# A change to a kernel

A Trainium2 kernel in Tile. Each change is traced through the code before it is run; then its result is given, and at the end why.

## The inputs

From the reference program:

~~~python
D_MODEL = 2048
BATCH = 1
SEQ = 256
DEPTH = 1
CONV_WIDTH = D_MODEL
CONV_K = 3
HEAD_DIM = 128
DILATED_PATTERNS = ((128, 1), (512, 4), (2048, 16))
N_GROUPS = 3
HEADS_PER_GROUP = 8
N_HEADS = N_GROUPS * HEADS_PER_GROUP
ATTN_WIDTH = N_HEADS * HEAD_DIM
ATTN_OUT_WIDTH = HEADS_PER_GROUP * HEAD_DIM
ROT_DIM = HEAD_DIM // 4
ROPE_THETA = 500000.0
BLOCK = 128
D_FF = 5632
FFN_CONV_K = 3
EPS = 1e-6
IN_COLS = 3 * CONV_WIDTH + 3 * ATTN_WIDTH + 2 * D_MODEL
kernel_name = "hybrid_shortconv_dilated_attn_convffn"
_drawn_inputs = setup_inputs
def setup_inputs(seed: int = 0) -> dict:
    key = jax.random.key(seed)
    ks = jax.random.split(key, 16)
    f32 = jnp.float32
    def normal(k, shape, fan_in):
        return jax.random.normal(k, shape, f32) * (fan_in ** -0.5)
    def gain(k, shape):
        return 1.0 + 0.01 * jax.random.normal(k, shape, f32)
    x = jax.random.normal(ks[0], (BATCH, SEQ, D_MODEL), f32)
    offset = jax.random.randint(ks[1], (BATCH, 1), 0, 1024, dtype=jnp.int32)
    positions = offset + jnp.arange(SEQ, dtype=jnp.int32)[None, :]
    return {
        "x": x,
        "positions": positions,
        "mix_norm": gain(ks[2], (DEPTH, D_MODEL)),
        "w_in": normal(ks[3], (DEPTH, D_MODEL, IN_COLS), D_MODEL),
        "conv_mix_w": normal(ks[4], (DEPTH, CONV_K, CONV_WIDTH), CONV_K),
        "w_conv_out": normal(ks[5], (DEPTH, CONV_WIDTH, D_MODEL), CONV_WIDTH),
        "q_norm": gain(ks[6], (DEPTH, HEAD_DIM)),
        "k_norm": gain(ks[7], (DEPTH, HEAD_DIM)),
        "w_attn_out": normal(ks[8], (DEPTH, ATTN_OUT_WIDTH, D_MODEL), ATTN_OUT_WIDTH),
        "w_merge_out": normal(ks[9], (DEPTH, D_MODEL, D_MODEL), D_MODEL),
        "ffn_norm": gain(ks[10], (DEPTH, D_MODEL)),
        "w_up": normal(ks[11], (DEPTH, D_MODEL, 2 * D_FF), D_MODEL),
        "ffn_conv_w": normal(ks[12], (DEPTH, FFN_CONV_K, 2 * D_FF), FFN_CONV_K),
        "w_down": normal(ks[13], (DEPTH, D_FF, D_MODEL), D_FF),
    }
def setup_inputs(seed=0):
    import zlib
    import numpy as np
    out = dict(_drawn_inputs(seed))
    spreads = {}
    factors = {'mix_norm': 5.826, 'q_norm': 8.0, 'k_norm': 8.0, 'ffn_norm': 8.0}
    for name, (base, spread) in spreads.items():
        noise = np.random.default_rng([zlib.crc32(name.encode()), seed]).standard_normal(out[name].shape)
        drawn = base * np.exp(spread * noise) if base else spread * noise
        out[name] = __import__('jax').numpy.asarray(drawn.astype(out[name].dtype))
    for name, factor in factors.items():
        out[name] = (out[name] * factor).astype(out[name].dtype)
    return out
~~~

## The kernel

This version passes the check below.

~~~python
import math
from contextlib import ExitStack
import numpy as np
import concourse.bass as bass
import concourse.tile as tile
from concourse import mybir
from concourse.masks import make_identity
from concourse._compat import with_exitstack
F32 = mybir.dt.float32
F32R = mybir.dt.float32r
I32 = mybir.dt.int32
AF = mybir.ActivationFunctionType
ALU = mybir.AluOpType
AX = mybir.AxisListType
P = 128
D = 2048
S = 256
NT = S // P
KT = D // P
HD = 128
SLOTS = 8
GROUPS = 3
DILATIONS = (1, 4, 16)
SPAN = 128
ATTN_W = GROUPS * SLOTS * HD
FF = 5632
CW = 512
FW = 256
NF = FW // P
ROT = 32
HALF_ROT = 16
THETA = 500000.0
EPS = 1e-6
SCALE = HD ** -0.5
NEG = -3.0e38
COL_CB, COL_CC, COL_CX = 0, D, 2 * D
COL_Q = 3 * D
COL_K = COL_Q + ATTN_W
COL_V = COL_K + ATTN_W
COL_GC = COL_V + ATTN_W
COL_GA = COL_GC + D
K4_BUFS = 24
K2_BUFS = 18
RAW_BUFS = 6
WARM = 7
SPLIT_BUFS = 3
LOAD_AHEAD = 8
SPLIT_AHEAD = 2
def _round_bits(v, bits):
    m, e = math.frexp(v)
    return math.ldexp(round(m * 2 ** bits), e - bits)
@with_exitstack
def hybrid_block(ctx: ExitStack, tc: tile.TileContext, x, positions, mix_norm, w_in, conv_mix_w,
                 w_conv_out, q_norm, k_norm, w_attn_out, w_merge_out, ffn_norm, w_up, ffn_conv_w,
                 w_down, out):
    nc = tc.nc
    PS = bass.MemoryType.PSUM
    cpool = ctx.enter_context(tc.tile_pool(name="consts", bufs=1))
    wpool = ctx.enter_context(tc.tile_pool(name="weights", bufs=1))
    kpool = ctx.enter_context(tc.tile_pool(name="work", bufs=K4_BUFS))
    spool = ctx.enter_context(tc.tile_pool(name="small", bufs=2))
    ps_mm = ctx.enter_context(tc.tile_pool(name="ps_mm", bufs=2, space=PS))
    ps_sc = ctx.enter_context(tc.tile_pool(name="ps_sc", bufs=1, space=PS))
    ps_one = ctx.enter_context(tc.tile_pool(name="ps_one", bufs=2, space=PS))
    def k4(name, dtype=F32):
        return kpool.tile([P, 4 * S], dtype, tag="k4", name=name)
    def k2(name, dtype=F32):
        return kpool.tile([P, 2 * S], dtype, tag="k2", name=name, bufs=K2_BUFS)
    def bank(name):
        return ps_one.tile([P, 512], F32, tag="one", name=name)
    chunks = []
    raws, splits = {}, {}
    issued = {"load": 0, "split": 0}
    def load_to(n):
        while issued["load"] < min(n, len(chunks)):
            i = issued["load"]
            w, r0, kc, c0, cw = chunks[i]
            raws[i] = wpool.tile([P, kc, cw], F32, tag="raw", name="raw", bufs=RAW_BUFS)
            nc.sync.dma_start(raws[i], w[r0:r0 + kc * P, c0:c0 + cw].rearrange("(k p) n -> p k n", p=P))
            issued["load"] += 1
    def split_to(n):
        while issued["split"] < min(n, len(chunks)):
            i = issued["split"]
            load_to(i + 1)
            raw = raws.pop(i)
            hi = wpool.tile(list(raw.shape), F32R, tag="whi", name="whi", bufs=SPLIT_BUFS)
            lo = wpool.tile(list(raw.shape), F32R, tag="wlo", name="wlo", bufs=SPLIT_BUFS)
            last["act"] = nc.scalar.activation(hi, raw, AF.Copy)
            last["dve"] = nc.vector.tensor_tensor(lo, raw, hi.bitcast(F32), op=ALU.subtract)
            splits[i] = (hi, lo)
            issued["split"] += 1
    last = {}
    side = []
    def after(n, fn):
        cur["n"] += 1
        side.append((cur["chunk"] + n, cur["n"], fn))
    cur = {"chunk": 0, "n": 0}
    def pump():
        while True:
            due = sorted(t for t in side if t[0] <= cur["chunk"])
            if not due:
                return
            side.remove(due[0])
            due[0][2]()
    def behind(fn):
        def run():
            with tc.issue_after(last["act"].ins), tc.issue_after(last["dve"].ins):
                fn()
        return run
    def flush_side():
        while side:
            t = min(side)
            side.remove(t)
            t[2]()
    blocks, steps = [], []
    def block(w, c0, r0, kts, mode, src, evac, name, kc=None):
        full, cw = (4, FW) if mode == "F" else (2, CW)
        kc = kc or full
        b = {"kts": kts, "mode": mode, "src": src, "evac": evac, "name": name}
        blocks.append(b)
        for k in range(0, kts, kc):
            steps.append((b, k, kc))
            chunks.append((w, r0 + k * P, kc, c0, cw))
    def interleave(n):
        half = n // 2
        for seq in (steps, chunks):
            head = seq[:n]
            seq[:n] = [head[i // 2 + (i % 2) * half] for i in range(n)]
    def run_blocks():
        for i, (b, k, kc) in enumerate(steps):
            kts, src = b["kts"], b["src"]
            if k == 0:
                b["ps"] = ps_mm.tile([P, 2, 512], F32, tag="mm", name="ps_" + b["name"])
            ps = b["ps"]
            cur["chunk"] = i
            pump()
            load_to(i + LOAD_AHEAD)
            split_to(i + SPLIT_AHEAD)
            hi, lo = splits.pop(i)
            end = k + kc >= kts
            order = [(j, m) for j in range(kc) for m in range(2)]
            if end and b is blocks[-1]:
                order.sort(key=lambda jm: jm[1])
            for j, m in order:
                kt = k + j
                xs = src(kt)
                first, last = kt == 0, kt == kts - 1
                if b["mode"] == "F":
                    w_ = slice(m * P, (m + 1) * P)
                    nc.tensor.matmul(ps[:, m, :], hi[:, j, w_], xs, start=first, stop=False)
                    nc.tensor.matmul(ps[:, m, :S], lo[:, j, w_], xs[:, :S], start=False, stop=last)
                else:
                    sh, sl = xs[:, m * P:(m + 1) * P], xs[:, S + m * P:S + (m + 1) * P]
                    nc.tensor.matmul(ps[:, m, :], sh, hi[:, j, :], start=first, stop=False)
                    nc.tensor.matmul(ps[:, m, :], sh, lo[:, j, :], start=False, stop=False)
                    nc.tensor.matmul(ps[:, m, :], sl, hi[:, j, :], start=False, stop=last)
            if end:
                b["evac"](ps)
    ident = cpool.tile([P, P], F32, name="ident")
    make_identity(nc, ident)
    ones = cpool.tile([P, P], F32, name="ones")
    nc.vector.memset(ones, 1.0)
    warm = ps_sc.tile([P, 4, S], F32, tag="sc", name="warm")
    for i in range(WARM):
        nc.tensor.matmul(warm[:, 0, :P], ones, ones, start=True, stop=True)
    x_v = x.rearrange("b (t p) d -> p (b t) d", p=P)
    def load_x(t_, c, cw):
        v = t_.rearrange("p (t n) -> p t n", t=NT)
        nc.sync.dma_start(v, x_v[:, :, c * cw:(c + 1) * cw])
        return v
    prow = cpool.tile([P, P], F32, name="prow")
    nc.scalar.dma_start(prow[0:16, :], mix_norm.rearrange("l (c p) -> (l c) p", p=P))
    fcw = cpool.tile([88, 3, P], F32, name="fcw")
    gq = cpool.tile([P, HD], F32, name="gq")
    gk = cpool.tile([P, HD], F32, name="gk")
    pos = cpool.tile([P, NT], I32, name="pos")
    cols = cpool.tile([P, 80], F32, name="cols")
    fconv = cpool.tile([P, 3, 88], F32, name="fconv")
    def first_gains():
        tp = bank("tp")
        nc.tensor.transpose(tp[:, :16], prow[0:16, :], ident[0:16, 0:16])
        return nc.vector.tensor_copy(cols[:, 0:16], tp[:, :16])
    prow2 = cpool.tile([64, P], F32, name="prow2")
    def late_params():
        nc.gpsimd.dma_start(prow2[0:16, :], ffn_norm.rearrange("l (c p) -> (l c) p", p=P))
        nc.gpsimd.dma_start(prow2[16:64, :], conv_mix_w.rearrange("l k (c p) -> (l k c) p", p=P))
        nc.gpsimd.dma_start(fcw, ffn_conv_w.rearrange("l k (c p) -> c (l k) p", p=P))
        nc.gpsimd.dma_start(gq, q_norm.to_broadcast([P, HD]))
        nc.gpsimd.dma_start(gk, k_norm.to_broadcast([P, HD]))
        nc.gpsimd.dma_start(pos, positions.rearrange("b (t p) -> p (b t)", p=P))
    def late_cols():
        tq = bank("tp")
        for k in range(3):
            nc.tensor.transpose(tq[:, k * 88:(k + 1) * 88], fcw[:, k, :], ident[0:88, 0:88])
        nc.tensor.transpose(tq[:, 264:328], prow2, ident[0:64, 0:64])
        nc.vector.tensor_copy(fconv.rearrange("p k c -> p (k c)"), tq[:, :264])
        nc.vector.tensor_copy(cols[:, 16:80], tq[:, 264:328])
    def row_squares(xs, ssq, c):
        junk = k2("junk")
        n = xs.shape[2]
        for t in range(NT):
            nc.scalar.activation(junk[:, :n], xs[:, t, :], AF.Square, accum_out=ssq[:, t, c:c + 1])
    def parts(t_):
        return t_.rearrange("p (k h s) -> p k h s", k=2, h=2)
    def transposed(xs, i, gain0, store, name):
        store[i] = k4(name, F32R)
        pv = parts(store[i])
        tp_ = bank("tp")
        for k in range(2):
            for t in range(NT):
                nc.tensor.transpose(tp_[:, k * S + t * P:k * S + (t + 1) * P],
                                    xs[:, t, k * P:(k + 1) * P], ident)
        for k in range(2):
            g = cols[:, gain0 + 2 * i + k:gain0 + 2 * i + k + 1]
            src = tp_[:, k * S:(k + 1) * S]
            h = nc.scalar.activation(pv[:, k, 0, :], src, AF.Copy, scale=g)
            l = nc.vector.scalar_tensor_tensor(pv[:, k, 1, :], src, g, pv.bitcast(F32)[:, k, 0, :],
                                               op0=ALU.mult, op1=ALU.subtract)
        return h, l
    def rms_rows(ssq, name):
        r = cpool.tile([P, NT], F32, name=name)
        rb = cpool.tile([P, S], F32, name=name + "b")
        nc.vector.tensor_reduce(r, ssq, axis=AX.X, op=ALU.add)
        nc.vector.tensor_scalar(r, r, 1.0 / D, EPS, op0=ALU.mult, op1=ALU.add)
        nc.scalar.activation(r, r, AF.Sqrt)
        nc.vector.reciprocal(r, r)
        return r, rb
    def rms_bcast(r, rb):
        dg = spool.tile([P, NT, P], F32, tag="dg", name="dg", bufs=1)
        for t in range(NT):
            nc.vector.tensor_scalar(dg[:, t, :], ident, r[:, t:t + 1], None, op0=ALU.mult)
        tp_ = bank("tp")
        nc.tensor.matmul(tp_[:, :S], ones, dg.rearrange("p t q -> p (t q)"), start=True, stop=True)
        nc.vector.tensor_copy(rb, tp_[:, :S])
    def v2(t_):
        return t_.rearrange("p (f s) -> p f s", f=NF)
    def bc(rb):
        return rb[:, None, :].to_broadcast([P, NF, S])
    def fsum(ps, name):
        a, u = k2(name + "a"), k2(name)
        nc.scalar.activation(v2(a), ps[:, :, S:], AF.Copy)
        nc.vector.tensor_tensor(v2(u), ps[:, :, :S], v2(a), op=ALU.add)
        return u
    def split2(t_, name):
        p4 = k4(name, F32R)
        pv = parts(p4)
        nc.scalar.activation(pv[:, :, 0, :], v2(t_), AF.Copy)
        nc.vector.tensor_tensor(pv[:, :, 1, :], v2(t_), pv.bitcast(F32)[:, :, 0, :], op=ALU.subtract)
        return p4
    def dwconv(u, tap, name):
        y = k2(name)
        uv, yv = v2(u), v2(y)
        for f in range(NF):
            nc.scalar.activation(yv[:, f, :], uv[:, f, :], AF.Copy, scale=tap(2, f))
            nc.vector.scalar_tensor_tensor(yv[:, f, 1:], uv[:, f, :S - 1], tap(1, f), yv[:, f, 1:],
                                           op0=ALU.mult, op1=ALU.add)
            nc.vector.scalar_tensor_tensor(yv[:, f, 2:], uv[:, f, :S - 2], tap(0, f), yv[:, f, 2:],
                                           op0=ALU.mult, op1=ALU.add)
        return y
    def src_of(store, b0=0):
        def src(kt):
            c, k = divmod(kt, 2)
            return store[b0 + c][:, k * 512:(k + 1) * 512]
        return src
    X = [None] * 8
    x_src = src_of(X)
    cy, m1 = [None] * 8, [None] * 8
    keep = {}
    def ev_cc(nb):
        def evac(ps):
            u = fsum(ps, "cc")
            def scaled():
                nc.vector.tensor_tensor(v2(u), v2(u), bc(rb1), op=ALU.mult)
                keep["cc"] = u
            after(4, scaled) if nb == 0 else scaled()
        return evac
    def ev_cx(nb):
        def evac(ps):
            u = fsum(ps, "cx")
            def convolved():
                nc.vector.tensor_tensor(v2(u), v2(u), bc(rb1), op=ALU.mult)
                nc.vector.tensor_tensor(u, u, keep.pop("cc"), op=ALU.mult)
                c = 32 + 2 * nb
                keep["y"] = dwconv(u, lambda k, f: cols[:, c + k * 16 + f:c + k * 16 + f + 1], "cy")
            after(3, convolved) if nb == 0 else convolved()
        return evac
    def ev_cb(nb):
        def evac(ps):
            z = fsum(ps, "cb")
            nc.vector.tensor_tensor(v2(z), v2(z), bc(rb1), op=ALU.mult)
            nc.vector.tensor_tensor(z, z, keep.pop("y"), op=ALU.mult)
            cy[nb] = split2(z, "conv")
        return evac
    def ev_gate(store, nb):
        def evac(ps):
            g = fsum(ps, "gate")
            nc.vector.tensor_tensor(v2(g), v2(g), bc(rb1), op=ALU.mult)
            nc.scalar.activation(g, g, AF.Sigmoid)
            store[nb] = g
        return evac
    gconv, gattn = [None] * 8, [None] * 8
    def ev_conv_out(nb):
        def evac(ps):
            m1[nb] = fsum(ps, "m1")
            nc.vector.tensor_tensor(m1[nb], m1[nb], gconv[nb], op=ALU.mult)
        return evac
    rot = {}
    def rope_tables():
        n = NT * HALF_ROT
        inv = [float(np.float32(THETA ** (-i * (2.0 / ROT)))) for i in range(HALF_ROT)]
        def t(name):
            return spool.tile([P, n], F32, tag=name, name=name, bufs=1)
        posf = cpool.tile([P, NT], F32, name="posf")
        nc.vector.tensor_copy(posf, pos)
        freq = cpool.tile([P, HALF_ROT], F32, name="freq")
        for i in range(HALF_ROT):
            nc.vector.memset(freq[:, i:i + 1], inv[i])
        ang = t("ang")
        for q in range(NT):
            nc.vector.tensor_scalar(ang[:, q * HALF_ROT:(q + 1) * HALF_ROT], freq, posf[:, q:q + 1],
                                    None, op0=ALU.mult)
        MAGIC = 1.5 * 2.0 ** 23
        TWO_PI = 2.0 * math.pi
        def nearest(dst, src, unit):
            nc.vector.tensor_scalar(dst, src, MAGIC * unit, None, op0=ALU.add)
            nc.vector.tensor_scalar(dst, dst, -MAGIC * unit, None, op0=ALU.add)
        def axpy(dst, a, c, b):
            nc.vector.scalar_tensor_tensor(dst, a, c, b, op0=ALU.mult, op1=ALU.add)
        tmp, turns, part = t("tmp"), t("turns"), t("part")
        nc.vector.memset(turns, 0.0)
        for unit in (2.0 ** 20, 2.0 ** 9):
            nearest(part, ang, unit)
            axpy(ang, part, -1.0, ang)
            nc.vector.tensor_scalar(part, part, 1.0 / unit, None, op0=ALU.mult)
            frac = math.fmod(unit / TWO_PI, 1.0)
            frac -= round(frac)
            big = round(frac * 2.0 ** 12) / 2.0 ** 12
            t2 = t("t2")
            nc.vector.tensor_scalar(t2, part, big, None, op0=ALU.mult)
            nearest(tmp, t2, 1.0)
            axpy(t2, tmp, -1.0, t2)
            axpy(t2, part, frac - big, t2)
            nc.vector.tensor_tensor(turns, turns, t2, op=ALU.add)
        c1 = _round_bits(TWO_PI, 12)
        c2 = _round_bits(TWO_PI - c1, 12)
        c3 = TWO_PI - c1 - c2
        def wrap(a):
            nc.vector.tensor_scalar(tmp, a, 1.0 / TWO_PI, None, op0=ALU.mult)
            nearest(tmp, tmp, 1.0)
            for c in (c1, c2, c3):
                axpy(a, tmp, -c, a)
        wrap(ang)
        axpy(ang, turns, TWO_PI, ang)
        wrap(ang)
        nc.vector.tensor_scalar(ang, ang, 3.1415925, -3.1415925, op0=ALU.min, op1=ALU.max)
        sin, hs = t("sin"), t("hs")
        nc.scalar.activation(sin, ang, AF.Sin)
        nc.scalar.activation(hs, ang, AF.Sin, scale=0.5)
        cosd = cpool.tile([P, NT, 2, HALF_ROT], F32, name="cosd")
        sind = cpool.tile([P, NT, 2, HALF_ROT], F32, name="sind")
        nc.vector.tensor_tensor(hs, hs, hs, op=ALU.mult)
        sv, hv = (a.rearrange("p (t i) -> p t i", t=NT) for a in (sin, hs))
        for h in range(2):
            nc.vector.tensor_scalar(cosd[:, :, h, :], hv, -2.0, 1.0, op0=ALU.mult, op1=ALU.add)
            nc.vector.tensor_scalar(sind[:, :, h, :], sv, (-1.0, 1.0)[h], None, op0=ALU.mult)
        rot["cos"], rot["sin"] = cosd, sind
    masks = []
    def make_masks():
        for t in range(NT):
            n = (t + 1) * P
            m = cpool.tile([P, GROUPS, n], F32, name=f"mask{t}")
            d = spool.tile([P, n], I32, tag="maskd", name="maskd", bufs=1)
            nc.gpsimd.iota(d, pattern=[[-1, n]], base=t * P, channel_multiplier=1)
            for g, dil in enumerate(DILATIONS):
                if dil == 1:
                    nc.gpsimd.memset(m[:, g, :], 0.0)
                    nc.gpsimd.affine_select(m[:, g, :], m[:, g, :], pattern=[[1, n]], base=SPAN - t * P,
                                            channel_multiplier=-1, compare_op=ALU.is_ge, fill=NEG)
                else:
                    e = spool.tile([P, n], I32, tag="maske", name="maske", bufs=1)
                    nc.vector.tensor_scalar(e, d, dil - 1, None, op0=ALU.bitwise_and)
                    nc.vector.tensor_scalar(m[:, g, :], e, 0.0, NEG, op0=ALU.not_equal, op1=ALU.mult)
                nc.gpsimd.affine_select(m[:, g, :], m[:, g, :], pattern=[[-1, n]], base=t * P,
                                        channel_multiplier=1, compare_op=ALU.is_ge, fill=NEG)
            masks.append(m)
    qT, kT, vS = {}, {}, {}
    att = [None] * 4
    def ev_qk(store, gain, g, name):
        def evac(ps):
            qs = k4(name + "s").rearrange("p (t n) -> p t n", t=NT)
            for t in range(NT):
                nc.scalar.activation(qs[:, t, :], ps[:, t, :], AF.Copy, scale=r1[:, t:t + 1])
            store[g] = k4(name + "T").rearrange("p (h s) -> p h s", h=4)
            def normed(t):
                q = qs[:, t, :]
                sq = k2(name + "q")
                nc.scalar.activation(sq, q, AF.Square)
                rs = spool.tile([P, 4], F32, tag="rs", name="rs")
                nc.vector.tensor_reduce(rs, sq.rearrange("p (h d) -> p h d", d=HD), axis=AX.X, op=ALU.add)
                nc.vector.tensor_scalar(rs, rs, 1.0 / HD, EPS, op0=ALU.mult, op1=ALU.add)
                nc.scalar.activation(rs, rs, AF.Sqrt)
                nc.vector.reciprocal(rs, rs)
                qh = q.rearrange("p (h d) -> p h d", d=HD)
                nc.vector.tensor_tensor(qh, qh, rs[:, :, None].to_broadcast([P, 4, HD]), op=ALU.mult)
                nc.vector.tensor_tensor(qh, qh, gain[:, None, :].to_broadcast([P, 4, HD]), op=ALU.mult)
                sv = sq[:, :4 * ROT].rearrange("p (h d) -> p h d", d=ROT)
                av = sq[:, 256:256 + 4 * ROT].rearrange("p (h d) -> p h d", d=ROT)
                cb = rot["cos"][:, t].rearrange("p a i -> p (a i)")[:, None, :].to_broadcast([P, 4, ROT])
                for a, b in ((0, 1), (1, 0)):
                    sb = rot["sin"][:, t, a, :][:, None, :].to_broadcast([P, 4, HALF_ROT])
                    nc.vector.tensor_tensor(sv[:, :, a * HALF_ROT:(a + 1) * HALF_ROT],
                                            qh[:, :, b * HALF_ROT:(b + 1) * HALF_ROT], sb, op=ALU.mult)
                nc.vector.tensor_tensor(av, qh[:, :, :ROT], cb, op=ALU.mult)
                nc.vector.tensor_tensor(qh[:, :, :ROT], av, sv, op=ALU.add)
            def turned(t):
                tp_ = bank("tp")
                for h in range(4):
                    nc.tensor.transpose(tp_[:, h * P:(h + 1) * P], qs[:, t, h * HD:(h + 1) * HD], ident)
                nc.scalar.copy(store[g][:, :, t * P:(t + 1) * P], tp_.rearrange("p (h s) -> p h s", h=4))
            for t in range(NT):
                after(1 + t, lambda t=t: normed(t))
                after(5 + t, lambda t=t: turned(t))
        return evac
    def ev_v(g):
        def evac(ps):
            vS[g] = k4("v").rearrange("p (t n) -> p t n", t=NT)
            for t in range(NT):
                nc.scalar.activation(vS[g][:, t, :], ps[:, t, :], AF.Copy, scale=r1[:, t:t + 1])
        return evac
    def attend(half, s, t, ctxt):
        n = (t + 1) * P
        blocks_ = [(g, kb) for g in range(GROUPS) for kb in range(t + 1)]
        nb = len(blocks_)
        def scores():
            if s % 2 == 0 and t == 0:
                att[half * 2 + s // 2] = k4("att", F32R)
            sc = ps_sc.tile([P, 4, S], F32, tag="sc", name="sc")
            for g in range(GROUPS):
                nc.tensor.matmul(sc[:, g, :n], qT[g][:, s, t * P:(t + 1) * P], kT[g][:, s, :n],
                                 start=True, stop=True)
            sm = spool.tile([P, GROUPS, n], F32, tag=f"sm{t}", name="sm", bufs=1)
            mx = spool.tile([P, 4], F32, tag="mx", name="mx")
            nc.vector.tensor_tensor(sm, sc[:, :GROUPS, :n], masks[t], op=ALU.add)
            nc.vector.tensor_reduce(mx[:, 0:1], sm, axis=AX.XY, op=ALU.max)
            nc.vector.tensor_scalar(mx[:, 1:2], mx[:, 0:1], -SCALE, None, op0=ALU.mult)
            nc.scalar.activation(sm, sm, AF.Exp, bias=mx[:, 1:2], scale=SCALE, accum_out=mx[:, 2:3])
            nc.vector.reciprocal(mx[:, 3:4], mx[:, 2:3])
            nc.vector.tensor_scalar(sm, sm, mx[:, 3:4], None, op0=ALU.mult)
            ctxt["sm"] = sm
        def turned():
            sm = ctxt["sm"]
            pT = spool.tile([P, nb, P], F32, tag=f"pT{t}", name="pT", bufs=1)
            for b0 in range(0, nb, 3):
                tp_ = bank("tp")
                for i, (g, kb) in enumerate(blocks_[b0:b0 + 3]):
                    nc.tensor.transpose(tp_[:, i * P:(i + 1) * P], sm[:, g, kb * P:(kb + 1) * P], ident)
                eng = nc.vector.tensor_copy if b0 else nc.scalar.copy
                eng(pT[:, b0:b0 + 3, :].rearrange("p b q -> p (b q)"), tp_[:, :3 * P])
            ctxt["pT"] = pT
        def values():
            pT, pv = ctxt["pT"], bank("pv")
            for i, (g, kb) in enumerate(blocks_):
                nc.tensor.matmul(pv[:, :P], vS[g][:, kb, s * HD:(s + 1) * HD], pT[:, i, :],
                                 start=i == 0, stop=i == nb - 1)
            av = parts(att[half * 2 + s // 2])
            o = slice(t * P, (t + 1) * P)
            nc.scalar.activation(av[:, s % 2, 0, o], pv[:, :P], AF.Copy)
            nc.vector.tensor_tensor(av[:, s % 2, 1, o], pv[:, :P], av.bitcast(F32)[:, s % 2, 0, o],
                                    op=ALU.subtract)
        return scores, turned, values
    def ev_attention(half, evac0):
        def evac(ps):
            evac0(ps)
            n = KT // 2 - 2
            for s in range(4):
                for t in range(NT):
                    for d, fn in zip((0, 3, 6), attend(half, s, t, {})):
                        after(n + d, fn)
                    n += 1 + t
        return evac
    mg = [None] * 8
    def ev_attn_out(nb):
        def evac(ps):
            z = fsum(ps, "mz")
            nc.vector.tensor_tensor(z, z, gattn[nb], op=ALU.mult)
            nc.vector.tensor_tensor(z, z, m1[nb], op=ALU.add)
            mg[nb] = split2(z, "mg")
        return evac
    x2, H2 = [None] * 4, [None] * 8
    ssq2 = cpool.tile([P, NT, 4], F32, name="ssq2")
    norm2 = {}
    def ev_merge(nb):
        def evac(ps):
            x2[nb] = load_x(k4("x2"), nb, CW)
            nc.vector.tensor_tensor(x2[nb], ps, x2[nb], op=ALU.add)
            for half in range(2):
                after(half, lambda half=half: transposed(x2[nb][:, :, half * 2 * P:(half + 1) * 2 * P],
                                                         2 * nb + half, 16, H2, "h2"))
            row_squares(x2[nb], ssq2, nb)
            if nb == 3:
                norm2["r"], norm2["rb"] = rms_rows(ssq2, "r2")
                after(3, lambda: rms_bcast(norm2["r"], norm2["rb"]))
        return evac
    act = {}
    def ev_up(b, is_val):
        def evac(ps):
            u = fsum(ps, "up")
            nc.vector.tensor_tensor(v2(u), v2(u), bc(norm2["rb"]), op=ALU.mult)
            c = b * 2 + (44 if is_val else 0)
            y = dwconv(u, lambda k, f: fconv[:, k, c + f:c + f + 1], "upc")
            if is_val:
                nc.vector.tensor_tensor(y, y, keep.pop("silu"), op=ALU.mult)
                act[b] = split2(y, "act")
            else:
                nc.scalar.activation(y, y, AF.Silu)
                keep["silu"] = y
        return evac
    out_v = out.rearrange("b (t p) d -> p (b t) d", p=P)
    def ev_down(nb, last):
        def evac(ps):
            if not last:
                nc.vector.tensor_tensor(x2[nb], ps, x2[nb], op=ALU.add)
                return
            for t in range(NT):
                nc.vector.tensor_tensor(x2[nb][:, t], ps[:, t], x2[nb][:, t], op=ALU.add)
                nc.sync.dma_start(out_v[:, t, nb * CW:(nb + 1) * CW], x2[nb][:, t])
        return evac
    W_in, W_co, W_ao, W_mo, W_up, W_dn = (w[0] for w in (w_in, w_conv_out, w_attn_out, w_merge_out, w_up, w_down))
    for nb in range(8):
        block(W_in, COL_CC + nb * FW, 0, KT, "F", x_src, ev_cc(nb), "cc", 4 if nb else 2)
        block(W_in, COL_CX + nb * FW, 0, KT, "F", x_src, ev_cx(nb), "cx", 4 if nb else 2)
        block(W_in, COL_CB + nb * FW, 0, KT, "F", x_src, ev_cb(nb), "cb")
    cy_src = src_of(cy)
    for nb in range(8):
        block(W_in, COL_GC + nb * FW, 0, KT, "F", x_src, ev_gate(gconv, nb), "gc")
        block(W_co, nb * FW, 0, KT, "F", cy_src, ev_conv_out(nb), "co")
    for half in range(2):
        for g in range(GROUPS):
            c = (g * SLOTS + half * 4) * HD
            block(W_in, COL_Q + c, 0, KT, "T", x_src, ev_qk(qT, gq, g, "q"), "q")
            block(W_in, COL_K + c, 0, KT, "T", x_src, ev_qk(kT, gk, g, "k"), "k")
        for g in range(GROUPS):
            c = (g * SLOTS + half * 4) * HD
            ev = ev_v(g)
            if g == GROUPS - 2:
                ev = ev_attention(half, ev)
            block(W_in, COL_V + c, 0, KT, "T", x_src, ev, "v")
        for nb in range(4 * half, 4 * half + 4):
            block(W_in, COL_GA + nb * FW, 0, KT, "F", x_src, ev_gate(gattn, nb), "ga")
    at_src = src_of(att)
    for nb in range(8):
        block(W_ao, nb * FW, 0, SLOTS, "F", at_src, ev_attn_out(nb), "ao")
    m_src = src_of(mg)
    for nb in range(4):
        block(W_mo, nb * CW, 0, KT, "T", m_src, ev_merge(nb), "mo")
    h_src = src_of(H2)
    NB = FF // FW
    for b0, b1 in ((0, NB // 2), (NB // 2, NB)):
        for b in range(b0, b1):
            block(W_up, b * FW, 0, KT, "F", h_src, ev_up(b, False), "ug")
            block(W_up, FF + b * FW, 0, KT, "F", h_src, ev_up(b, True), "uv")
        a_src = src_of(act, b0)
        for nb in range(4):
            block(W_dn, nb * CW, b0 * FW, 2 * (b1 - b0), "T", a_src, ev_down(nb, b1 == NB), "dn")
    interleave(2 * KT // 2)
    ssq1 = cpool.tile([P, NT, 8], F32, name="ssq1")
    xt = []
    for i in range(8):
        xt.append(load_x(k2("x"), i, FW))
        if i < 3:
            load_to(2 * i + 2)
    r1 = rb1 = None
    def rms_first():
        nonlocal r1, rb1
        r1, rb1 = rms_rows(ssq1, "r1")
    with tc.issue_after(first_gains().ins):
        split_to(1)
    h0, l0 = transposed(xt[0], 0, 0, X, "xT")
    with tc.issue_after(h0.ins), tc.issue_after(l0.ins):
        split_to(2)
    for i in range(8):
        if i:
            after(2 * i - 1, lambda i=i: transposed(xt[i], i, 0, X, "xT"))
        after(2 * i + 2, behind(lambda i=i: row_squares(xt[i], ssq1, i)))
    after(6, behind(late_params))
    after(16, rms_first)
    after(18, lambda: rms_bcast(r1, rb1))
    after(18, late_cols)
    after(40, behind(rope_tables))
    after(50, behind(make_masks))
    run_blocks()
    flush_side()
_INS = ["x", "positions", "mix_norm", "w_in", "conv_mix_w", "w_conv_out", "q_norm", "k_norm",
        "w_attn_out", "w_merge_out", "ffn_norm", "w_up", "ffn_conv_w", "w_down"]
def kernel(**inputs):
    import concourse.bacc as _bacc
    from concourse.bass_utils import run_bass_kernel_spmd as _run
    nc = _bacc.Bacc("TRN2", target_bir_lowering=False, num_devices=1)
    arrays, args = {}, []
    for name in _INS:
        a = np.ascontiguousarray(inputs[name])
        arrays[f"in_{name}"] = a
        args.append(nc.dram_tensor(f"in_{name}", a.shape, mybir.dt.from_np(a.dtype), kind="ExternalInput").ap())
    o = nc.dram_tensor("out_0", (1, S, D), F32, kind="ExternalOutput").ap()
    with tile.TileContext(nc) as tc:
        hybrid_block(tc, *args, o)
    r = _run(nc, [arrays], core_ids=[0])
    return r.results[0]["out_0"]
~~~

## The check

Each version is built for the chip and then run in the instruction-level simulator with its race detector on. The run must end, and the outputs must be finite and agree with the reference within bounds. A version can fail by a data race, a semaphore race, a deadlock, NaN or inf, wrong values, a read of memory that it has not written, or a refusal by the build. The simulator fills memory that was never written with NaN and refuses most reads of bytes that still belong to an earlier tile. Tile gives a tile its slot at its first write; tiles of one tag take their slots in the order in which the code first writes them, while other ready work may be reordered; a deadlock over slots is found when the kernel is built.

## Change 1, to the kernel above

~~~diff
--- before.py
+++ after.py
@@ -39,8 +39,8 @@
 COL_V = COL_K + ATTN_W
 COL_GC = COL_V + ATTN_W
 COL_GA = COL_GC + D
-K4_BUFS = 24
-K2_BUFS = 18
+K4_BUFS = 23
+K2_BUFS = 16
 RAW_BUFS = 6
 WARM = 7
 SPLIT_BUFS = 3
~~~

### Trace

1. Hunk, line one: `K4_BUFS` 24 → 23. It is the `bufs` of pool `work`, so tag `k4` ([128, 1024] fp32, 4 KiB per partition) has 23 slots. Hunk, line two: `K2_BUFS` 18 → 16, so tag `k2` ([128, 512] fp32, 2 KiB per partition) has 16 slots. No PSUM bank, shape or index changes, and SBUF use only falls (8 KiB per partition), so no space sum is needed.

2. `k4`, early and middle phases. X takes 8 tiles, live until the last "ga" block of half 1, and cy takes 8, live until the last "co" block: 16. In a half, `ev_qk` makes `qs` and a `store[g]` tile. `qs` is last read by `turned(1)` at `after(6)`, and the next T block ends 8 chunks later, so one `qs` is live at a time. After the three v blocks, half 1 holds X 8 + qT 3 + kT 3 + vS 3 + att 4 = 21.

3. Does half 0's q/k/v set still hold slots when half 1 starts? `ev_attention` starts at n = 6; s = 3, t = 1 gives n = 6 + 9 + 1 = 16, and `values` runs at 16 + 6 = 22 chunks after the end of v1. Behind v1 come v2 (8 chunks) and four "ga" blocks (16), 24 in all. The set is last read before half 1's first q block, so the 21 stands.

4. `k4`, late phases. "ao": att 4 + mg 8 = 12. "mo": mg 8 + x2 4 + H2 up to 8 = 20 at most. FFN: H2 8 + x2 4 + act 11 (b = 0..10, NB // 2 = 11) = 23, exactly the new count. Does act[11] then block? It is first written after the four "dn" blocks of the first half, whose last reads of act[0..10] precede it in the code. `split2` takes only the one `k4` tile. 23 is tight and closes.

5. `k2`, start. Eight "x" tiles are written first; xt[i] is last read by `row_squares` at `after(2i + 2)`, the last at chunk 16. cc and cx of nb = 0 are interleaved, 8 chunks each, ending at chunks 14 and 15. By then xt[0..5] or more have had their last readers issued, so a few xt, one junk and the cc/cx temporaries are live, well below 16.

6. `k2`, the conv output. For each nb, `ev_gate(gconv, nb)` leaves one tile, and `ev_conv_out` runs `m1[nb] = fsum(ps, "m1")`, multiplied in place by `gconv[nb]`, which frees gconv[nb]. m1[nb] is read next only in `ev_attn_out`: `nc.vector.tensor_tensor(z, z, m1[nb], op=ALU.add)`. After nb = 7, eight slots are held by m1. Peak here is 7 m1 + gconv[7] + a + u = 10.

7. `k2`, attention. `normed` takes one short-lived `sq` per call. "ga" blocks nb = 0..3 follow half 0: `store[nb] = g` keeps the tile, used in place by the sigmoid, until `tensor_tensor(z, z, gattn[nb], ...)` in "ao". After half 0: 8 + 4 = 12. Half 1's `sq` fits in 13 or 14.

8. "ga" blocks nb = 4..7 of half 1. `fsum` does `a, u = k2(name + "a"), k2(name)`, writes a by ScalarE, then writes u with a as an input. While u is written both are held. nb = 4: 12 + 2 = 14. nb = 5: 15. nb = 6: 14 kept + 2 = 16, just full; a is freed, leaving 15. nb = 7: a takes slot 16, and u needs a seventeenth.

9. Can any of the 16 be released before u is written? a is read by the instruction that writes u, so its release waits for that write. The eight m1 and gattn[0..6] are read only by "ao" evacuations. Could "ao" be scheduled first? `ev_attn_out(0)` begins with `fsum(ps, "mz")`, which needs two `k2` tiles of its own, and tiles of one tag are first written in code order, so "mza" stands behind gattn[7]. The `sq` tiles of half 1 and every earlier tile are already released and give nothing. The wait has no way out.

10. Cross-check with the passing value: at "ao" nb = 0, 8 m1 + 8 gattn + mza + mz = 18, exactly the old `K2_BUFS`. So 18 was the minimum; 17 would already have failed there, and 16 fails one block earlier.

11. Ranking. The `k4` cut is met exactly by 23 tiles and does no harm. The `k2` cut makes u of the eighth attention gate wait for a slot that only its own write, or instructions behind it, can free. This holds on every schedule and concerns slots, so the build should find the cycle before any value is computed. The forecast is a deadlock.

Verdict before the run: it deadlocks (chance of passing: 2 in 100).

### Result

The version deadlocked.

~~~text
DeadlockException: Deadlock detected!
Tile gate_8636 (needed by I-8638, InstTensorTensor from kernel.py::242) is waiting for a slot of tag 'k2' of pool 'work' (bufs=16); all of that tag's slots are held by gate_6044, gate_6227, gate_6354, gate_6464, gate_8216, gate_8399, gate_8526, gatea_8635, m1_2970, m1_3159, m1_3348, m1_3537, m1_3726, m1_3915, m1_4104, m1_4293.
Tile ps_ao_8695 (needed by I-8702, InstMatmult from kernel.py::150) is waiting for a slot of tag 'mm' of pool 'ps_mm' (bufs=2); all of that tag's slots are held by ps_ao_8641, ps_ga_8531.
Tile whi_8752 (needed by I-8754, InstActivation from kernel.py::88) is waiting for a slot of tag 'whi' (without tag= or offset=, a tile's tag is its name) of pool 'weights' (bufs=3); all of that tag's slots are held by whi_8666, whi_8698, whi_8720.
Tile raw_8750 (needed by I-8751, InstDMACopy from kernel.py::79) is waiting for a slot of tag 'raw' (without tag= or offset=, a tile's tag is its name) of pool 'weights' (bufs=6); all of that tag's slots are held by raw_8591, raw_8613, raw_8642, raw_8664, raw_8696, raw_8718.
If the tiles on a line above must be live at the same time, raise bufs= for their tag or give some of them another tag.
  line 605, in kernel: with tile.TileContext(nc) as tc:
~~~

## Trying a fix

Step 8 found it: the seven gate tiles, gatea_8635 and eight m1 tiles are the 16 holders, and gate_8636 is the seventeenth `k2` request. Step 10's count of 18 at "ao" fixes the repair: the `K2_BUFS` line is the fault, and `K4_BUFS = 23` stays.

~~~diff
--- before.py
+++ after.py
@@ -41,5 +41,5 @@
 COL_GA = COL_GC + D
 K4_BUFS = 23
-K2_BUFS = 16
+K2_BUFS = 18
 RAW_BUFS = 6
 WARM = 7
~~~

With 18 slots, the eighth gate brings `k2` to 17, and the first "ao" block reaches 8 + 8 + 2 = 18, which fits. The remaining risk is `K4_BUFS = 23`, possibly hidden by the first deadlock: the FFN needs 8 H2 + 4 x2 + 11 act = 23, and the "dn" readers of the first act set precede act[11]. Space still falls by 4 KiB per partition against the passing kernel, so a pass is likely. Chance of passing: 96 in 100.

The patched version passed the check.

The run confirms that 18 `k2` slots with 23 `k4` slots build and give right values in the check; the patched version was not run on a chip. The patch cures the deadlock by giving up the `k2` cut, 4 KiB of the 8 KiB per partition that the change saved, and keeps the `k4` cut. It adds no order. No run tried 17 `k2` slots, so the minimum of 18 rests on the count.

## Why change 1 failed

The deciding rule is that a tag has `bufs` slots, given at first write in code order, so a tile wanted later cannot be served first to free a slot. It comes from the statement of the check. The same lines stood in the original kernel, where 18 `k2` slots protected them. The `mm`, `whi` and `raw` lines of the message are likely the backlog behind the gate.

On a chip. The build stops while the instructions are being ordered, so no program exists and nothing reaches a chip.

The trace in hindsight. Step 8 decided it, with its count of 15 kept tiles, `a` in slot 16 and `u` wanting a seventeenth.

Step 9 is loose in "are read only by "ao" evacuations": `ev_conv_out` also reads each m1 in its in-place multiply, and `ev_gate` reads each gate in its multiply and sigmoid. Those reads come earlier, and the remaining ones are in "ao", so its conclusion stands.

The first result settles that `k2` with 16 slots fails at the eighth gate. The patched version settles that 18 slots suffice, and it bears out step 4: 23 `k4` slots carried the build and the run through the FFN.

To carry over. When a change cuts the `bufs` of a shared tag, count the tiles kept for a later phase and add every temporary that one evacuation holds at the same time, such as both `a` and `u` in `fsum`. Do this for every phase, at each block up to and including the first one that frees the tiles kept there; the peaks of two tags can lie in different phases, as those of `k2` and `k4` do here.
